# A change to a kernel

A Trainium2 kernel in raw Bass. Each change is traced through the code before it is run; then its result is given, and at the end why.

## The inputs

From the reference program:

~~~python
D_MODEL = 2048
BATCH = 1
SEQ = 256
DEPTH = 1
DEC_BATCH = 8
DEC_SEQ = 4
PAST_LEN = 1024
PAGE_SIZE = 128
HEAD_DIM = 128
A_GROUPS = ((128, 1), (512, 4), (2048, 16))
A_HPG = 2
A_HEADS = A_HPG * len(A_GROUPS)
A_QBLK = 128
B_HEADS = 4
B_BLOCK = 256
B_TOPK = 3
B_QBLK = 128
C_CHUNK = 128
C_GROUPS = 4
C_GROUP_DIM = 128
C_WIDTH = C_GROUPS * C_GROUP_DIM
D_WINDOWS = (2, 4, 8, 16)
D_GROUP_DIM = 128
D_WIDTH = len(D_WINDOWS) * D_GROUP_DIM
D_STATE = max(D_WINDOWS) - 1
D_FF = 5632
CONV_W = 3
REL_BUCKETS = 32
REL_MAX_EXACT = 16
REL_MAX_DIST = 2048
N_BIAS_HEADS = A_HEADS + B_HEADS
N_BRANCH = 4
EPS = 1e-6
NEG = -1e30
A_W = A_HEADS * HEAD_DIM
A_OUT = A_HPG * HEAD_DIM
B_W = B_HEADS * HEAD_DIM
OFF_AQ = 0
OFF_AK = OFF_AQ + A_W
OFF_AV = OFF_AK + A_W
OFF_BQ = OFF_AV + A_W
OFF_BK = OFF_BQ + B_W
OFF_BV = OFF_BK + B_W
OFF_C = OFF_BV + B_W
OFF_D = OFF_C + 2 * C_WIDTH
OFF_G = OFF_D + D_WIDTH
N_IN = OFF_G + N_BRANCH * D_MODEL
~~~

The reference program's inputs, by name, type and shape:

~~~text
x_prompt: float32 [1, 256, 2048]
x_sample: float32 [8, 4, 2048]
cache_win0: float32 [1, 8, 128, 2, 2, 128]
cache_win1: float32 [1, 8, 512, 2, 2, 128]
cache_win2: float32 [1, 8, 1024, 2, 2, 128]
cache_k: float32 [1, 80, 128, 4, 128]
cache_v: float32 [1, 80, 128, 4, 128]
page_table: int32 [8, 8]
state_pool: float32 [1, 8, 15, 512]
state_conv: float32 [1, 8, 2, 11264]
rel_bias_table: float32 [32, 10]
norm_mix_pre: float32 [1, 2048]
w_in: float32 [1, 2048, 13568]
c_ln_g: float32 [1, 512]
c_ws: float32 [1, 4, 128, 128]
c_bs: float32 [1, 4, 128]
d_w: float32 [1, 4, 128, 128]
d_scale: float32 [1, 512]
p_a: float32 [1, 256, 2048]
p_b: float32 [1, 512, 2048]
p_c: float32 [1, 512, 2048]
p_d: float32 [1, 512, 2048]
w_o: float32 [1, 2048, 2048]
norm_mix_post: float32 [1, 2048]
norm_ffn_pre: float32 [1, 2048]
w_up: float32 [1, 2048, 11264]
conv_w: float32 [1, 3, 11264]
conv_b: float32 [1, 11264]
w_down: float32 [1, 5632, 2048]
norm_ffn_post: float32 [1, 2048]
~~~

## The kernel

This version passes the check below. Parts that the changes do not touch are left out, as marked.

~~~python
from contextlib import ExitStack
import numpy as np
import concourse.bass as bass
from concourse import mybir
F32 = mybir.dt.float32
F32R = mybir.dt.float32r
I32 = mybir.dt.int32
ALU = mybir.AluOpType
ACT = mybir.ActivationFunctionType
AX = mybir.AxisListType
P = 128
D_MODEL, KC = 2048, 16
NP_TOK, NB, NT = 256, 8, 4
NS = NB * NT
TOK = NP_TOK + NS
DILATION = (1, 4, 16)
TAPS = 128
A_HEADS, B_HEADS, HPG = 6, 4, 2
N_HEADS = A_HEADS + B_HEADS
PAST, PAGE, NPG = 1024, 128, 8
WIN_LEN = (128, 512, 1024)
# ... lines 22 to 24 left out
D_FF = 5632
# ... lines 26 to 29 left out
Q_A, K_A, V_A, Q_B, K_B, V_B, U_C, V_C, X_D, N_MIX = 0, 6, 12, 18, 22, 26, 30, 34, 38, 42
# ... lines 31 to 33 left out
N_O = 14
SEG = 4
UNIT_COLS = 512
N_RAW, N_SPLIT = 4, 2
U_MIX = 44
U_GATE = U_MIX + 4 * 20
# ... lines 40 to 42 left out
HW = 2 + NP_TOK + NB * (2 + NT)
# ... lines 44 to 47 left out
        self.sem, self.known, self.key = sem, known, key
        self.n, self.round = 0, None
    def step(self, name, by=1):
        self.n += by
        self.known[self.key, name] = (self.n, self.round)
        return by
# ... lines 54 to 59 left out
    def at(self, name, i=None, back=0):
        n, loop = self.known.get((self.key, name), (1, None))
        if loop is None:
            return n
        per = self.known.get((self.key, "per", loop), 0)
        n -= back * per
        assert n >= 0, (self.key, name)
        return n if i is None else i * per + n
# ... lines 68 to 102 left out
def build(nc, known, d, o, ctx):
    def sem(name):
        return ctx.enter_context(nc.semaphore(name))
    base = (nc.sbuf_base + 63) // 32 * 32
    CH = TOK * 4
    R_XN = base
    R_Z = R_XN + 2 * KC * CH
    R_RAW = R_Z + 49152
    R_SPLIT = R_RAW + N_RAW * 8192
    R_M = R_SPLIT + 2 * N_SPLIT * 8192
    R_VTOK = R_M + N_O * CH
    R_U = R_VTOK + 2 * 1280 * 4 + 256
    R_SMALL = R_M + 2 * KC * CH
    assert R_U + 10240 <= R_SMALL
    def sb(name, shape, dt, at):
        return nc.alloc_sbuf_tensor_at(name, shape, dt, offset=at)
    small = [R_SMALL]
    def keep(name, shape, dt=F32):
        n = 4
        for s in shape[1:]:
            n *= s
        at = small[0]
        small[0] += (n + 31) // 32 * 32
        return sb(name, shape, dt, at)
    xn_hi = sb("xn_hi", [P, KC, TOK], F32R, R_XN)
    xn_lo = sb("xn_lo", [P, KC, TOK], F32R, R_XN + KC * CH)
    Z = sb("Z", [P, N_MIX, TOK], F32, R_Z)
    w_raw = [sb(f"w_raw{s}", [P, SEG, UNIT_COLS], F32, R_RAW + 8192 * s) for s in range(N_RAW)]
    w_hi = [sb(f"w_hi{s}", [P, SEG, UNIT_COLS], F32R, R_SPLIT + 8192 * s) for s in range(N_SPLIT)]
# ... lines 132 to 143 stand in the diff
    pooled = sb("pooled", [P, 4, TOK], F32, R_RAW + 13568)
    vn = sb("vn", [P, 4, TOK], F32, R_RAW + 18176)
# ... lines 146 to 170 left out
    O_lo = sb("O_lo", [P, N_O, TOK], F32R, R_Z + N_O * CH)
# ... lines 172 to 174 left out
    M_hi = sb("M_hi", [P, KC, TOK], F32R, R_M)
    M_lo = sb("M_lo", [P, KC, TOK], F32R, R_M + KC * CH)
    m_T = sb("m_T", [P, KC, TOK], F32, R_Z)
# ... lines 178 to 184 stand in the diff
    act_hi = sb("act_hi", [P, 4, TOK], F32R, R_M + 19584)
    act_lo = sb("act_lo", [P, 4, TOK], F32R, R_M + 24192)
# ... lines 187 to 199 stand in the diff
    tab_t = keep("tab_t", [33, NT, N_HEADS, NT])
    tab_all = keep("tab_all", [33, N_HEADS, NT])
    pages = keep("pages", [1, NB * NPG], I32)
# ... lines 203 to 207 left out
    bs_own = keep("bs_own", [1, 4, NB, NT])
    wd = keep("wd", [NS, 4, NB, NT])
    col = keep("col", [P, 16])
# ... lines 211 to 218 stand in the diff
        raise ValueError(f"SBUF: {small[0]} over {nc.sbuf_usable_end}")
    NORM = {"mix_pre": 0, "mix_post": 16, "ffn_pre": 32, "ffn_post": 48, "c_ln": 64, "d_scale": 68}
    ps = nc.alloc_psum_tensor("ps", [P, 8, 512], F32)
    u_dram = nc.dram_tensor("u_dram", [N_HEADS, P, 384], F32)
    x_dram = nc.dram_tensor("x_dram", [P, KC, TOK], F32)
    def view(t, n_part, off, dims):
        a = t[:]
        return bass.AP(a.tensor, a.offset + off, [[a.ap[0][0], n_part]] + dims)
    pe = Count(sem("pe_done"), known, "pe")
    act = Count(sem("act_done"), known, "act")
    dve = Count(sem("dve_done"), known, "dve")
    pool = Count(sem("pool_done"), known, "pool")
# ... lines 231 to 237 stand in the diff
    copied = sem("copied")
    n_stored = [0]
    hi_ready, lo_ready, unit_done = sem("hi_ready"), sem("lo_ready"), sem("unit_done")
    z_copied = sem("z_copied")
    sig_ready, p_used = sem("sig_ready"), sem("p_used")
    merge_step, merged_f, merged_hi, merged_lo = sem("merge_step"), sem("merged_f"), sem("merged_hi"), sem("merged_lo")
    m_copied = sem("m_copied")
# ... lines 245 to 247 left out
    gelu_done, act_f, act_hi_ready, act_ready = sem("gelu_done"), sem("act_f"), sem("act_hi_ready"), sem("act_ready")
    block = ctx.enter_context(nc.Block())
    def store(e, dst, src):
        n_stored[0] += 16
        e.dma_start(dst, src).then_inc(stored, 16)
# ... lines 253 to 261 left out
    def unit_no(u0, per, i, j):
        if isinstance(i, int):
            return u0 + per * i + j, (u0 + per * i + j) // N_RAW, j % N_RAW, j % N_SPLIT
        return i * per + (u0 + j), i * (per // N_RAW) + (u0 + j) // N_RAW, j % N_RAW, j % N_SPLIT
    def ffn_unit(i, j):
        if isinstance(i, int) and i == 0:
            return unit_no(U_FFN, 12, 0, j)
        return unit_no(U_FFN - 4, 12, i, j)
    @block.sync
    def _(sp):
        sp.dma_start(x_nat[:, 0:2, :], d["x_prompt"][0].rearrange("(m p) c -> p m c", p=P)).then_inc(landed["x"], 16)
        sp.dma_start(x_nat[0:NS, 2, :], d["x_sample"].rearrange("n t c -> (n t) c")).then_inc(landed["x"], 16)
        def load(no, src):
            u, _, slot, _ = no
            if not isinstance(u, int) or u >= N_RAW:
                need = u - (N_RAW - 1)
                if not isinstance(need, int):
                    need = sp.snap(sp.to_reg(need))
                    sp.wait_ge(landed["x"], 32)
                sp.wait_ge(lo_ready, need)
            sp.dma_start(w_raw[slot][:, 0:src.shape[1], 0:src.shape[2]], src).then_inc(w_landed[slot], 16)
# ... lines 283 to 285 left out
        def mix_group(i, h, g):
            for j in range(4):
                load(unit_no(4, 8, i, 4 * h + j), rows(w_in, j * 512, SEG, g * UNIT_COLS))
        for j in range(4):
# ... lines 290 to 298 stand in the diff
            for h in range(2):
# ... lines 300 to 304 left out
        def store(dst, src):
            n_stored[0] += 16
            sp.dma_start(dst, src).then_inc(stored, 16)
        for m in range(2):
            sp.wait_ge(act.sem, act.at(("k_tok", m)))
            sp.wait_ge(dve.sem, dve.at(("v_tok", m)))
            for g in range(3):
# ... lines 312 to 314 left out
                dst = o[2 + g][0, 0, t0:t0 + P]
# ... lines 316 to 321 left out
        for g in range(3):
            L = WIN_LEN[g] + (NT if g == 2 else 0)
            dst = o[9 + g][0]
# ... lines 325 to 337 left out
        sp.wait_ge(dve.sem, dve.at(("P", NU - 1)))
# ... lines 339 to 380 left out
        def down(i):
# ... lines 382 to 392 left out
        for c in range(7):
            nk = 13 if c < 2 * FC - 84 else 12
            r = c * TAIL
            for t, rows_out in ((0, o[8][0, 0]), (2, o[16][0].rearrange("n t c -> (n t) c"))):
                k = rows_out.shape[0]
                dst = bass.AP(rows_out.tensor, rows_out.offset + c * P, [[2 * D_FF, k], [7 * P, nk], [1, P]])
                store(dst, tail_rows[r + t:r + t + k, 0:nk, :])
        for m in range(3):
# ... lines 401 to 403 left out
                store(o[0][0, m * P:m * P + P], y_nat[:, m, :])
# ... lines 405 to 411 stand in the diff
        e.memset(ones[:, :], 1.0).then_inc(pool.sem, pool.step("ones"))
# ... lines 413 to 416 left out
        e.memset(tab[32:33, :], NEG).then_inc(pool.sem, pool.step("tab_neg"))
        e.wait_ge(pool.sem, pool.at("tab_neg"))
        e.memset(tab_t[:, :, :, :], 0.0).then_inc(pool.sem, pool.step("tab_t0"))
        e.wait_ge(lo_ready, U_MIX)
# ... lines 421 to 453 left out
        for g in range(3):
            for h in range(HPG):
                src = z_own[:, Q_A + 2 * g + h, :].rearrange("p (n t) -> p n t", t=NT)
# ... lines 457 to 470 left out
        e.wait_ge(dve.sem, dve.at(("ffn_pre", "lo", 3)))
# ... lines 472 to 486 left out
                                  view(H[s], P, HS + NT + k, [[HW, 4], [NT + 2, NB]])).then_inc(tails_put, 1)
# ... lines 488 to 503 stand in the diff
                ("small", spread[:, :], d["c_spread"]),
                ("small", same[:, :], d["c_same"]),
                ("small", rank[:, :], d["c_rank"])):
            e.dma_start(dst, src).then_inc(landed[name], 16)
        def hi(no, k=SEG, n=UNIT_COLS):
            u, r, slot, s = no
            e.wait_ge(w_landed[slot], r * 16 + 16)
            if not isinstance(u, int) or u >= N_SPLIT:
                e.wait_ge(unit_done, u - 1)
            e.activation(w_hi[s][:, 0:k, 0:n], w_raw[slot][:, 0:k, 0:n], ACT.Copy).then_inc(hi_ready, 1)
# ... lines 514 to 522 stand in the diff
        def norm_hi(tag, src, q):
# ... lines 524 to 534 stand in the diff
        e.wait_ge(dve.sem, dve.at(("x_T", KC - 2)))
        e.wait_ge(act.sem, act.at(("x_T", KC - 1)))
# ... lines 537 to 550 stand in the diff
                    hi(unit_no(4, 8, i, 4 * h + j))
                    if j == 1:
                        z_out(i * 2 + h, h, 4, i * 8 + (4 + 4 * h))
        for g in range(2):
            for j in range(4):
                hi(unit_no(36 + 4 * g, 8, 0, j), n=256 if g else UNIT_COLS)
# ... lines 557 to 566 stand in the diff
        e.dma_start(dw[:, :, :], d["d_w"][0].rearrange("g c e -> c g e")).then_inc(landed["dw"], 16)
        e.wait_ge(landed["u"], 16)
        e.dma_start(hist_rows[:, :], d["state_pool"][0].rearrange("n j c -> (n j) c")).then_inc(landed["hist"], 16)
# ... lines 570 to 577 left out
        e.activation(sq_c[:, :, :], vn[:, :, :], ACT.Square).then_inc(act.sem, act.step("xc_sq"))
# ... lines 579 to 609 left out
        with e.Fori(0, NB) as i:
# ... lines 611 to 613 left out
            for b in (0, 2):
                e.wait_ge(pe.sem, pe.at(("kTa", b), i))
                e.activation(kt_a[:, b, :], ps[:, b, :], ACT.Copy).then_inc(act.sem, act.step(("kt_a", b)))
# ... lines 617 to 622 left out
            e.activation(pt_b[0:NS, 8, :], ps[0:NS, 7, 128:144], ACT.Copy).then_inc(act.sem, act.step("pt_b"))
# ... lines 624 to 631 left out
            e.activation(oa[:, :], ps[0:8, 6, 0:256], ACT.Identity, scale=col[0:8, 5:6]).then_inc(act.sem, act.step("oa"))
# ... lines 633 to 652 stand in the diff
        e.dma_start(x1[:, :, :], x_dram.ap()).then_inc(landed["x_back"], 16)
        for c in range(8):
            rows_in = d["state_conv"][0].rearrange("n t c -> (n t) c")
# ... lines 656 to 672 stand in the diff
        root("ffn_pre")
        for q in range(4):
            norm_hi("ffn_pre", xw_b, q)
        def h_out(i, s, done):
            e.wait_ge(unit_done, done)
# ... lines 678 to 680 left out
            src = ps[:, 4 * s:4 * s + 4, :]
            e.activation(H[s][:, :, 2:HS], src[:, :, 0:NP_TOK], ACT.Copy).then_inc(h_copied, 1)
            e.activation(view(H[s], P, HS + 2, [[HW, 4], [NT + 2, NB], [1, NT]]),
                         view(ps, P, 2048 * s + NP_TOK, [[512, 4], [NT, NB], [1, NT]]), ACT.Copy).then_inc(h_copied, 1)
        def act_high(i):
            e.wait_ge(act_f, i)
            e.activation(act_hi[:, :, 0:NP_TOK], hc[0][:, :, 0:NP_TOK], ACT.Copy).then_inc(act_hi_ready, 1)
            e.activation(view(act_hi, P, NP_TOK, [[TOK, 4], [NT, NB], [1, NT]]),
                         view(hc[0], P, HS, [[HW, 4], [NT + 2, NB], [1, NT]]), ACT.Copy).then_inc(act_hi_ready, 1)
# ... lines 690 to 697 stand in the diff
                hi(ffn_unit(i, j))
# ... lines 699 to 707 stand in the diff
            if down:
                hi(ffn_unit(i, 10))
                hi(ffn_unit(i, 11))
        ffn_round(0)
        ffn_round(1)
# ... lines 713 to 720 stand in the diff
        e.wait_ge(pe.sem, pe.at("tailT"))
        e.activation(tail_rows[:, 0:12, :], view(ps, 7 * TAIL, 0, [[P, 12], [1, P]]), ACT.Copy)\
# ... lines 723 to 735 left out
    def _(e):
        def lo(no, k=SEG, n=UNIT_COLS):
            u, _, slot, s = no
            e.wait_ge(hi_ready, u + 1)
            e.tensor_tensor(w_lo[s][:, 0:k, 0:n], w_raw[slot][:, 0:k, 0:n], w_hi[s][:, 0:k, 0:n].bitcast(F32),
                            ALU.subtract).then_inc(lo_ready, 1)
        def variance(tag, bank, n, name):
            e.wait_ge(pe.sem, pe.at(name))
            e.tensor_scalar(stat[:, 0, :], ps[:, bank, 0:TOK], 1.0 / n, EPS, ALU.mult, ALU.add)\
                .then_inc(dve.sem, dve.step((tag, "var")))
        def rstd(tag):
# ... lines 747 to 764 stand in the diff
        e.tensor_copy(view(tab_t, 33, 0, [[4, N_HEADS], [41, NT]]), view(tab, 33, 0, [[1, N_HEADS], [0, NT]]))\
# ... lines 766 to 784 stand in the diff
                lo(unit_no(4, 8, i, j))
# ... lines 786 to 790 left out
        e.wait_ge(lo_ready, U_MIX)
        e.scalar_tensor_tensor(out=vn[:, :, :], in0=view(ps, P, 6 * 512, [[0, 4], [1, TOK]]), scalar=-1.0 / 512,
                               in1=Z[:, V_C:X_D, :], op0=ALU.mult, op1=ALU.add).then_inc(dve.sem, dve.step("xc"))
        e.wait_ge(landed["x_saved"], 16)
        for m in range(3):
            e.wait_ge(pe.sem, pe.at(("tok", 2 * m + 1)))
            n = P if m < 2 else NS
            dst = v_tok[:, m, :] if m < 2 else v_own[:, :]
            e.tensor_copy(dst, view(ps, n, 3 * 512, [[1, 1280]])).then_inc(dve.sem, dve.step(("v_tok", m)))
# ... lines 800 to 832 left out
        sums = [xe_b, xe_a, xe_b, xe_a]
# ... lines 834 to 846 left out
        def logits(k):
            groups, oc, m = units[k]
            ng, nk, h0 = len(groups), (m + 1) * P, groups[0][3]
            n = ng * nk
            e.wait_ge(pe.sem, pe.at(("S", k)))
# ... lines 852 to 856 left out
                                   op0=ALU.mult, op1=ALU.add).then_inc(dve.sem, dve.step(("L", k)))
            e.wait_ge(dve.sem, dve.at(("L", k)))
# ... lines 859 to 868 left out
                .then_inc(dve.sem, dve.step(("P", k)))
# ... lines 870 to 888 left out
        with e.Fori(0, NB) as i:
# ... lines 890 to 941 left out
            e.wait_ge(pe.sem, pe.at("ota", i))
# ... lines 943 to 948 stand in the diff
                            O_hi[:, 7 * h:7 * h + 7, :].bitcast(F32), ALU.subtract)\
                .then_inc(dve.sem, dve.step(("O_lo", h)))
        with e.Fori(0, 4) as i:
            def merge(b):
                e.wait_ge(unit_done, i * 20 + (U_MIX + 5 * b + 5))
                e.wait_ge(sig_ready, i * 4 + (b + 1))
                if b == 0:
                    e.wait_ge(merged_lo, i)
                dst = tmp if b else acc
                e.tensor_tensor(dst[:, :, :], ps[:, 4:8, 0:TOK], sig[:, :, :], ALU.mult).then_inc(p_used, 1)
                if b:
                    e.wait_ge(p_used, i * 4 + (b + 1))
                    if b >= 2:
# ... lines 962 to 987 stand in the diff
            e.tensor_tensor(x1[:, 4 * q:4 * q + 4, :], x1[:, 4 * q:4 * q + 4, :], m_T[:, 4 * q:4 * q + 4, :], ALU.add)\
                .then_inc(dve.sem, dve.step(("x1", q)))
# ... lines 990 to 999 stand in the diff
                e.wait_ge(hist_put, i * 4 + (2 * s + 2))
            base = 12 * s + 6 * (k // 2)
            for tap in range(3):
                for c in (k, k + 1):
                    w = [view(conv, P, i * 4 + (FC * s + c + 88 * r), [[1, 1]]) for r in range(4)]
                    src = H[s][:, c, tap:tap + HW - 2]
                    dst = hc[s][:, c, 0:HW - 2]
                    if tap == 0:
                        e.tensor_scalar(dst, src, w[0], w[3], ALU.mult, ALU.add).then_inc(conv_step, 1)
# ... lines 1009 to 1012 left out
        def product(i):
            e.wait_ge(gelu_done, i)
            e.wait_ge(conv_step, i * 24)
            e.tensor_tensor(hc[0][:, :, 0:HW - 2], hc[0][:, :, 0:HW - 2], hc[1][:, :, 0:HW - 2], ALU.mult)\
                .then_inc(act_f, 1)
        def act_low(i):
            e.wait_ge(act_hi_ready, i * 2)
            e.tensor_tensor(act_lo[:, :, 0:NP_TOK], hc[0][:, :, 0:NP_TOK], act_hi[:, :, 0:NP_TOK].bitcast(F32),
                            ALU.subtract).then_inc(act_ready, 1)
            lo_own = view(act_lo, P, NP_TOK, [[TOK, 4], [NT, NB], [1, NT]])
            hi_own = act_hi[:, :, NP_TOK:TOK].rearrange("p c (n t) -> p c n t", t=NT).bitcast(F32)
            e.tensor_tensor(lo_own, view(hc[0], P, HS, [[HW, 4], [NT + 2, NB], [1, NT]]), hi_own,
                            ALU.subtract).then_inc(act_ready, 1)
        def y_add(i, j, no):
            e.wait_ge(unit_done, no[0] + 1)
            e.wait_ge(y_added, i * 4 + (j - 0))
            e.tensor_tensor(m_T[:, 4 * j:4 * j + 4, :], ps[:, 4 * (j % 2):4 * (j % 2) + 4, 0:TOK],
                            m_T[:, 4 * j:4 * j + 4, :], ALU.add).then_inc(y_added, 1)
        def ffn_round(i):
            fixed = isinstance(i, int)
# ... lines 1033 to 1042 stand in the diff
            if down:
                act_low(i)
            for j in range(3, 7):
                lo(ffn_unit(i, j))
# ... lines 1047 to 1052 stand in the diff
                y_add(i, 0, ffn_unit(i, 8))
                lo(ffn_unit(i, 10))
# ... lines 1055 to 1058 left out
            conv_pair(i, 1, 2)
        ffn_round(0)
# ... lines 1061 to 1072 stand in the diff
        lo(ffn_unit(11, 3))
        y_add(11, 2, ffn_unit(11, 2))
# ... lines 1075 to 1081 stand in the diff
                .then_inc(dve.sem, dve.step(("yf", q)))
        for m in range(3):
# ... lines 1084 to 1087 left out
                .then_inc(dve.sem, dve.step(("y", m)))
    @block.tensor
# ... lines 1090 to 1099 stand in the diff
            u, _, _, s = no
            e.wait_ge(lo_ready, u + 1)
            for r in range(k):
                for c in range(n):
                    dst = ps[:, 4 * side + c, 0:TOK]
                    cols = slice(c * P, c * P + P)
                    e.matmul(dst, w_hi[s][:, r, cols], x_hi[:, k0 + r, :], start=first and r == 0, stop=False)
                    e.matmul(dst, w_hi[s][:, r, cols], x_lo[:, k0 + r, :], start=False, stop=False)
                    mm = e.matmul(dst, w_lo[s][:, r, cols], x_hi[:, k0 + r, :], start=False,
# ... lines 1109 to 1127 stand in the diff
                k = act if c % 2 else dve
                e.wait_ge(k.sem, k.at(("x_T", c - 2)))
            for m in range(3):
# ... lines 1131 to 1144 stand in the diff
                group([unit_no(4, 8, i, 4 * h + j) for j in range(4)], 1 - h)
        e.wait_ge(z_copied, 8)
        group([unit_no(36, 8, 0, j) for j in range(4)], 1)
        e.wait_ge(z_copied, 9)
        group([unit_no(40, 8, 0, j) for j in range(4)], 0, n=2)
# ... lines 1150 to 1219 left out
            mm.then_inc(pe.sem, pe.step(("S", k)))
# ... lines 1221 to 1227 left out
            e.wait_ge(dve.sem, dve.at(("P", k)))
# ... lines 1229 to 1241 left out
        def head_rows(h0, nh, t=None):
# ... lines 1243 to 1260 left out
        with e.Fori(0, NB) as i:
# ... lines 1262 to 1379 left out
            for h in range(2):
# ... lines 1381 to 1410 stand in the diff
                if not fixed or i > 0:
# ... lines 1412 to 1417 stand in the diff
        def down(i, j0):
            e.wait_ge(act_ready, i * 2)
            for j in range(4):
                if j < 2:
                    e.wait_ge(h_copied, i * 4 + (2 * j + 2) if j0 else 44)
# ... lines 1423 to 1429 stand in the diff
            ffn_round(i)
        down(11, 0)
        e.wait_ge(tails_put, 66)
        e.wait_ge(y_added, 4 + 4 * 10 + 4)
        for k in range(13):
            n = 7 * TAIL if k < 12 else 4 * TAIL
# ... lines 1436 to 1442 stand in the diff
            n = P if m < 2 else NS
# ... lines 1444 to 1475 left out
~~~

## The check

Each version is built for the chip and then run in the instruction-level simulator with its race detector on. The run must end, and the outputs must be finite and agree with the reference within bounds. A version can fail by a data race, a semaphore race, a deadlock, NaN or inf, wrong values, a read of memory that it has not written, or a refusal by the build. The simulator fills memory that was never written with NaN and refuses most reads of bytes that still belong to an earlier tile. The race detector takes semaphore waits and drains, with what follows from them, as order. Queue order serves between TensorE's matmuls and transposes, except in the row-tile case below; on another engine it does not order a compute instruction's write after an earlier compute instruction's read, whatever the distance. It also counts as data races, when nothing orders them, two engines on one PSUM bank and 32-partition quadrant, reads included; two matmuls from different row tiles of one tiling mode into one bank and quadrant; and two Pool instructions in which different Q7 cores both read or both write the same 16 partitions, the cores being counted from each operand's start partition. A wait on an engine's compute instruction covers its earlier compute instructions. Most reads of SBUF or PSUM bytes last written under another tensor's name are refused, padding included.

## Change 1, to the kernel above

~~~diff
--- before.py
+++ after.py
@@ -132,12 +132,13 @@
     w_lo = [sb(f"w_lo{s}", [P, SEG, UNIT_COLS], F32R, R_SPLIT + 8192 * (N_SPLIT + s)) for s in range(N_SPLIT)]
     x_nat = sb("x_nat", [P, 3, D_MODEL], F32, R_Z)
     xw = sb("xw", [P, KC, TOK], F32, R_Z + 3 * D_MODEL * 4)
-    sq_a = sb("sq_a", [P, 2, SEG, TOK], F32, R_Z + 3 * D_MODEL * 4)
+    sq_a = sb("sq_a", [P, 4, SEG, TOK], F32, R_Z + 3 * D_MODEL * 4)
     oh_prompt = sb("oh_prompt", [33, 4, 384], F32, R_Z + 3 * D_MODEL * 4 + KC * CH)
     x_T = sb("x_T", [P, KC, TOK], F32, R_M)
     prow = sb("prow", [88, 4, P], F32, R_M + KC * CH)
     nrow = sb("nrow", [72, P], F32, R_M + KC * CH + 2048)
     tabx = sb("tabx", [33, N_HEADS, P], F32, R_M + KC * CH + 2560)
+    urow = sb("urow", [P, 4, 384], F32, R_U)
     U = sb("U", [P, N_HEADS, 256], F32, R_U)
     xe_a = sb("xe_a", [P, 4, XE], F32, R_RAW)
     xe_b = sb("xe_b", [P, 4, XE], F32, R_RAW + 6784)
@@ -178,7 +179,7 @@
     x1 = sb("x1", [P, KC, TOK], F32, R_Z + KC * CH)
     hist_c = sb("hist_c", [P, 2 * FC, 16], F32, R_Z + 2 * KC * CH)
     crow = sb("crow", [P, 11, P], F32, R_Z + 2 * KC * CH + 2 * FC * 64)
-    sq_b = sb("sq_b", [P, 2, SEG, TOK], F32, R_M + 22528)
+    sq_b = sb("sq_b", [P, 4, SEG, TOK], F32, R_XN)
     xw_b = sb("xw_b", [P, KC, TOK], F32, R_M)
     H = [sb(f"H{s}", [P, 4, HW], F32, R_M + 4896 * s) for s in range(2)]
     hc = [sb(f"hc{s}", [P, 4, HW], F32, R_M + 9792 + 4896 * s) for s in range(2)]
@@ -187,13 +188,14 @@
     tails = sb("tails", [P, 2 * FC, TAIL], F32, R_M + 28800)
     tail_rows = sb("tail_rows", [7 * TAIL, 13, P], F32, R_RAW)
     y_nat = sb("y_nat", [P, 3, D_MODEL], F32, R_XN)
-    sq_f = sb("sq_f", [P, 2, SEG, TOK], F32, R_XN + 24576)
+    sq_f = sb("sq_f", [P, 4, SEG, TOK], F32, R_M)
     ident = keep("ident", [P, P])
     ones = keep("ones", [P, P])
     conv = keep("conv", [P, 4, 2 * FC])
     gains = keep("gains", [P, 72])
     stat = keep("stat", [P, 3, TOK])
-    urow = keep("urow", [P, 2, 384])
+    hist_rows = sb("hist_rows", [120, 512], F32, small[0])
+    qpad_b = keep("qpad_b", [P, NB, 64])
     v_own = keep("v_own", [NS, 1280])
     z_own = keep("z_own", [P, 30, NS])
     tab = keep("tab", [33, N_HEADS])
@@ -211,8 +213,6 @@
     win0 = keep("win0", [P, 512])
     qs_b = keep("qs_b", [P, 64])
     qs_a = keep("qs_a", [P, QA])
-    hist_rows = sb("hist_rows", [120, 512], F32, R_SMALL + 512 * 2 + 1408 + 288 + 3 * CH)
-    qpad_b = sb("qpad_b", [P, NB, 64], F32, R_SMALL + 512 * 2 + 1408 + 288 + 3 * CH)
     xd_rows = sb("xd_rows", [NS, 2, 512], F32, small[0])
     small[0] += 4096
     if small[0] > nc.sbuf_usable_end:
@@ -231,7 +231,7 @@
     landed = {k: sem(f"landed_{k}") for k in
               ["prow", "nrow", "tab", "oh_prompt", "x", "u", "x_saved", "hist", "ws", "dw", "small", "pages",
                "oh_sample", "x_back", "crow", "win0"]}
-    u_stored = [sem("u_stored0"), sem("u_stored1")]
+    u_stored = [sem(f"u_stored{s}") for s in range(4)]
     w_landed = [sem(f"w_landed{s}") for s in range(N_RAW)]
     kv_landed = [sem(f"kv_landed{s}") for s in range(6)]
     stored = sem("stored")
@@ -290,9 +290,9 @@
             load(unit_no(0, 8, 0, j), rows(w_in, j * 512, SEG, 0))
         for h in range(N_HEADS):
             sp.wait_ge(act.sem, act.at(("urow", h)))
-            sp.dma_start(u_dram.ap()[h], urow[:, h % 2, :]).then_inc(u_stored[h % 2], 16)
-        for s in range(2):
-            sp.wait_ge(u_stored[s], 16 * N_HEADS // 2)
+            sp.dma_start(u_dram.ap()[h], urow[:, h % 4, :]).then_inc(u_stored[h % 4], 16)
+        for s in range(4):
+            sp.wait_ge(u_stored[s], 16 * len(range(s, N_HEADS, 4)))
         sp.dma_start(U[:, :, :], bass.AP(u_dram.ap().tensor, P - 1, [[383, P], [P * 384, N_HEADS], [1, 256]]))\
             .then_inc(landed["u"], 16)
         with sp.Fori(0, 4) as i:
@@ -405,7 +405,7 @@
             else:
                 store(o[1].rearrange("n t c -> (n t) c"), y_nat[0:NS, 2, :])
         sp.wait_ge(stored, n_stored[0])
-        sp.wait_ge(copied, 16 * 3)
+        sp.wait_ge(copied, 16 * 16)
     @block.gpsimd
     def _(e):
         e.memset(ident[:, :], 0.0).then_inc(pool.sem, pool.step("ident0"))
@@ -488,16 +488,16 @@
     @block.scalar
     def _(e):
         for name, dst, src in (
-                ("prow", prow[:, 0:3, :], d["conv_w"][0].rearrange("w (c p) -> c w p", p=P)),
-                ("prow", prow[:, 3, :], d["conv_b"][0].rearrange("(c p) -> c p", p=P)),
-                ("tab", tab[0:32, :], d["rel_bias_table"]),
-                ("oh_prompt", oh_prompt[:, :, :], d["c_prompt"].rearrange("b (g i) -> b g i", g=4)),
                 ("nrow", nrow[0:16, :], d["norm_mix_pre"][0].rearrange("(c p) -> c p", p=P)),
                 ("nrow", nrow[16:32, :], d["norm_mix_post"][0].rearrange("(c p) -> c p", p=P)),
                 ("nrow", nrow[32:48, :], d["norm_ffn_pre"][0].rearrange("(c p) -> c p", p=P)),
                 ("nrow", nrow[48:64, :], d["norm_ffn_post"][0].rearrange("(c p) -> c p", p=P)),
                 ("nrow", nrow[64:68, :], d["c_ln_g"][0].rearrange("(c p) -> c p", p=P)),
                 ("nrow", nrow[68:72, :], d["d_scale"][0].rearrange("(c p) -> c p", p=P)),
+                ("tab", tab[0:32, :], d["rel_bias_table"]),
+                ("prow", prow[:, 0:3, :], d["conv_w"][0].rearrange("w (c p) -> c w p", p=P)),
+                ("prow", prow[:, 3, :], d["conv_b"][0].rearrange("(c p) -> c p", p=P)),
+                ("oh_prompt", oh_prompt[:, :, :], d["c_prompt"].rearrange("b (g i) -> b g i", g=4)),
                 ("pages", pages[:, :], d["page_table"].rearrange("n q -> (n q)").rearrange("(a m) -> a m", a=1)),
                 ("small", bs[:, :, :], d["c_bs"]),
                 ("small", ramp[:, :], d["c_ramp"].to_broadcast([P, 64])),
@@ -514,9 +514,7 @@
         def squares(tag, src, sq, q, ready):
             for s, v in ready:
                 e.wait_ge(s, v)
-            if q >= 2:
-                e.wait_ge(pe.sem, pe.at((tag, "ss", q - 2)))
-            e.activation(sq[:, q % 2], src[:, 4 * q:4 * q + 4, :], ACT.Square).then_inc(act.sem, act.step((tag, "sq", q)))
+            e.activation(sq[:, q], src[:, 4 * q:4 * q + 4, :], ACT.Square).then_inc(act.sem, act.step((tag, "sq", q)))
         def root(tag):
             e.wait_ge(dve.sem, dve.at((tag, "var")))
             e.activation(stat[:, 1, :], stat[:, 0, :], ACT.Sqrt).then_inc(act.sem, act.step((tag, "sd")))
@@ -524,11 +522,6 @@
             e.wait_ge(dve.sem, dve.at((tag, "w", 4 * q + 3)))
             e.activation(xn_hi[:, 4 * q:4 * q + 4, :], src[:, 4 * q:4 * q + 4, :], ACT.Copy)\
                 .then_inc(act.sem, act.step((tag, "hi", q)))
-        for h in range(N_HEADS):
-            e.wait_ge(pe.sem, pe.at(("urow", h)))
-            if h >= 2:
-                e.wait_ge(u_stored[h % 2], 16 * (h // 2))
-            e.activation(urow[:, h % 2, :], ps[:, h % 4, 0:384], ACT.Copy).then_inc(act.sem, act.step(("urow", h)))
         for c in range(1, KC, 2):
             e.wait_ge(pe.sem, pe.at(("xT", c)))
             e.activation(x_T[:, c, :], ps[:, 5, 0:TOK], ACT.Copy).then_inc(act.sem, act.step(("x_T", c)))
@@ -537,14 +530,29 @@
         e.dma_start(x_dram.ap(), x_T[:, :, :]).then_inc(landed["x_saved"], 16)
         for q in range(4):
             squares("mix_pre", x_T, sq_a, q, [])
+        hi(unit_no(0, 8, 0, 0))
         root("mix_pre")
-        for q in range(4):
+        hi(unit_no(0, 8, 0, 1))
+        def bias_rows(h0, h1):
+            for h in range(h0, h1):
+                e.wait_ge(pe.sem, pe.at(("urow", h)))
+                if h >= 4:
+                    e.wait_ge(u_stored[h % 4], 16 * (h // 4))
+                e.activation(urow[:, h % 4, :], ps[:, 4 + h % 3, 0:384], ACT.Copy)\
+                    .then_inc(act.sem, act.step(("urow", h)))
+        bias_rows(0, 2)
+        norm_hi("mix_pre", xw, 0)
+        bias_rows(2, 3)
+        for q in range(1, 4):
             norm_hi("mix_pre", xw, q)
+        bias_rows(3, 6)
         def z_out(g, side, n, done):
             e.wait_ge(unit_done, done)
             e.activation(Z[:, bass.ds(g * 4, n), :], ps[:, 4 * side:4 * side + n, 0:TOK], ACT.Copy).then_inc(z_copied, 1)
-        for j in range(4):
-            hi(unit_no(0, 8, 0, j))
+        hi(unit_no(0, 8, 0, 2))
+        bias_rows(6, 9)
+        hi(unit_no(0, 8, 0, 3))
+        bias_rows(9, N_HEADS)
         with e.Fori(0, 4) as i:
             for h in range(2):
                 for j in range(4):
@@ -557,10 +565,6 @@
                 if j == 1:
                     z_out(8 + g, g, 4, 36 + 4 * g)
         z_out(10, 0, 2, U_MIX)
-        for g in range(3):
-            first = NT if g < 2 else 0
-            L = WIN_LEN[g] - first
-            e.dma_start(o[9 + g][0, :, 0:L], d[f"cache_win{g}"][0, :, first:WIN_LEN[g]]).then_inc(copied, 16)
         e.wait_ge(unit_done, U_MIX)
         e.dma_start(ws_nat[:, :, :], d["c_ws"][0].rearrange("g t s -> t g s")).then_inc(landed["ws"], 16)
         e.wait_ge(lo_ready, U_MIX)
@@ -633,20 +637,25 @@
         act.end(NB)
         e.wait_ge(pe.sem, pe.at("ota", NB - 1))
         e.wait_ge(dve.sem, dve.at("o_a", NB - 1))
+        for j in range(2):
+            hi(unit_no(U_MIX, 20, 0, j))
         for h in range(2):
             e.activation(O_hi[:, 7 * h:7 * h + 7, :], O[:, 7 * h:7 * h + 7, :], ACT.Copy)\
                 .then_inc(act.sem, act.step(("O_hi", h)))
         with e.Fori(0, 4) as i:
-            hi(unit_no(U_MIX, 20, i, 0))
             for b in range(4):
-                for j in range(1, 4):
+                for j in range(2, 4):
                     hi(unit_no(U_MIX, 20, i, 5 * b + j))
                 hi(unit_no(U_MIX, 20, i, 5 * b + 4), k=P_CHUNKS[b])
-                if b < 3:
-                    hi(unit_no(U_MIX, 20, i, 5 * b + 5))
+                hi(unit_no(U_MIX, 20, i, 5 * b + 5))
                 e.wait_ge(unit_done, i * 20 + (U_MIX + 5 * b + 4))
                 e.wait_ge(p_used, i * 4 + b)
                 e.activation(sig[:, :, :], ps[:, 0:4, 0:TOK], ACT.Sigmoid).then_inc(sig_ready, 1)
+                g, n0, nb = ((1, 0, 2), (2, 0, 1), (2, 1, 1), (0, 0, 2))[b]
+                first = NT if g < 2 else 0
+                e.dma_start(o[9 + g][0, bass.ds(i * 2 + n0, nb), 0:WIN_LEN[g] - first],
+                            d[f"cache_win{g}"][0, bass.ds(i * 2 + n0, nb), first:WIN_LEN[g]]).then_inc(copied, 16)
+                hi(unit_no(U_MIX, 20, i, 5 * b + 6))
             e.wait_ge(merged_f, i + 1)
             e.activation(M_hi[:, bass.ds(i * 4, 4), :], acc[:, :, :], ACT.Copy).then_inc(merged_hi, 1)
         e.wait_ge(merged_lo, 4)
@@ -656,17 +665,14 @@
             e.dma_start(crow[16 * c:16 * c + 16, :, :],
                         bass.AP(rows_in.tensor, rows_in.offset + c * P, [[2 * D_FF, 16], [8 * P, 11], [1, P]]))\
                 .then_inc(landed["crow"], 16)
-        with e.Fori(0, 2) as i:
-            for g in range(2):
-                for j in range(4):
-                    hi(unit_no(U_GATE, 8, i, 4 * g + j))
-                    if g and j == 1:
-                        e.wait_ge(unit_done, i * 8 + (U_GATE + 4))
-                        e.activation(m_T[:, bass.ds(i * 8, 4), :], ps[:, 0:4, 0:TOK], ACT.Copy).then_inc(m_copied, 1)
-            e.wait_ge(unit_done, i * 8 + (U_GATE + 8))
-            e.activation(m_T[:, bass.ds(i * 8 + 4, 4), :], ps[:, 4:8, 0:TOK], ACT.Copy).then_inc(m_copied, 1)
-        for q in range(4):
-            squares("mix_post", m_T, sq_b, q, [(m_copied, 4)])
+        for n in range(2, 18):
+            hi(unit_no(U_GATE, 8, 0, n))
+            if n % 4 == 1:
+                g = n // 4 - 1
+                e.wait_ge(unit_done, U_GATE + 4 * g + 4)
+                e.activation(m_T[:, 4 * g:4 * g + 4, :], ps[:, 4 * (g % 2):4 * (g % 2) + 4, 0:TOK], ACT.Copy)\
+                    .then_inc(m_copied, 1)
+                squares("mix_post", m_T, sq_b, g, [(m_copied, g + 1)])
         root("mix_post")
         for q in range(4):
             squares("ffn_pre", x1, sq_b, q, [(dve.sem, dve.at(("x1", q)))])
@@ -690,8 +696,9 @@
         def ffn_round(i):
             down = not isinstance(i, int) or i > 0
             u0 = ffn_unit(i, 0)[0]
-            hi(ffn_unit(i, 0))
-            hi(ffn_unit(i, 1))
+            if not isinstance(i, int):
+                hi(ffn_unit(i, 0))
+                hi(ffn_unit(i, 1))
             if down:
                 act_high(i)
             for j in range(2, 6):
@@ -699,9 +706,8 @@
             h_out(i, 0, u0 + 4)
             hi(ffn_unit(i, 6))
             hi(ffn_unit(i, 7))
-            if down:
-                hi(ffn_unit(i, 8))
-                hi(ffn_unit(i, 9))
+            for j in (8, 9):
+                hi(ffn_unit(i, j) if down else ffn_unit(1, j - 8))
             h_out(i, 1, u0 + 8)
             e.wait_ge(conv_step, i * 24 + 12)
             e.activation(hc[0][:, :, 0:HW - 2], hc[0][:, :, 0:HW - 2], ACT.Gelu_apprx_tanh).then_inc(gelu_done, 1)
@@ -713,8 +719,8 @@
         with e.Fori(2, 11) as i:
             ffn_round(i)
         hi(ffn_unit(11, 0))
+        act_high(11)
         hi(ffn_unit(11, 1))
-        act_high(11)
         hi(ffn_unit(11, 2))
         hi(ffn_unit(11, 3))
         e.wait_ge(lo_ready, 272)
@@ -747,18 +753,29 @@
             e.wait_ge(act.sem, act.at((tag, "sd")))
             e.reciprocal(stat[:, 2, :], stat[:, 1, :]).then_inc(dve.sem, dve.step((tag, "rstd")))
             e.wait_ge(dve.sem, dve.at((tag, "rstd")))
-        def scaled(tag, dst, src):
+        def scaled(tag, dst, src, q):
             g = NORM[tag]
-            for c in range(KC):
+            for c in range(4 * q, 4 * q + 4):
                 e.scalar_tensor_tensor(out=dst[:, c, :], in0=src[:, c, :], scalar=gains[:, g + c:g + c + 1],
                                        in1=stat[:, 2, :], op0=ALU.mult, op1=ALU.mult)\
                     .then_inc(dve.sem, dve.step((tag, "w", c)))
-        def norm_lo(tag, src):
-            for q in range(4):
-                e.wait_ge(act.sem, act.at((tag, "hi", q)))
-                e.tensor_tensor(xn_lo[:, 4 * q:4 * q + 4, :], src[:, 4 * q:4 * q + 4, :],
-                                xn_hi[:, 4 * q:4 * q + 4, :].bitcast(F32), ALU.subtract)\
-                    .then_inc(dve.sem, dve.step((tag, "lo", q)))
+        def norm_lo(tag, src, q):
+            e.wait_ge(act.sem, act.at((tag, "hi", q)))
+            e.tensor_tensor(xn_lo[:, 4 * q:4 * q + 4, :], src[:, 4 * q:4 * q + 4, :],
+                            xn_hi[:, 4 * q:4 * q + 4, :].bitcast(F32), ALU.subtract)\
+                .then_inc(dve.sem, dve.step((tag, "lo", q)))
+        def norm(tag, dst, src, before):
+            for q in (0, 1):
+                scaled(tag, dst, src, q)
+                before(q)
+                norm_lo(tag, dst, q)
+            for q in (2, 3):
+                scaled(tag, dst, src, q)
+            for q in (2, 3):
+                norm_lo(tag, dst, q)
+        for c in range(0, KC, 2):
+            e.wait_ge(pe.sem, pe.at(("xT", c)))
+            e.tensor_copy(x_T[:, c, :], ps[:, 4, 0:TOK]).then_inc(dve.sem, dve.step(("x_T", c)))
         e.wait_ge(landed["tab"], 16)
         e.wait_ge(pool.sem, pool.at("tab_t0"))
         e.tensor_copy(tabx[:, :, :], view(tab, 33, 0, [[1, N_HEADS], [0, P]])).then_inc(dve.sem, dve.step("tabx"))
@@ -766,19 +783,15 @@
             .then_inc(dve.sem, dve.step("tab_t"))
         e.tensor_copy(tab_all[:, :, :], view(tab, 33, 0, [[1, N_HEADS], [0, NT]]))\
             .then_inc(dve.sem, dve.step("tab_all"))
-        e.wait_ge(pe.sem, pe.at("prowT"))
-        e.tensor_copy(conv[:, :, :], view(ps, P, 7 * 512, [[88, 4], [1, 88]])).then_inc(dve.sem, dve.step("conv"))
         e.wait_ge(pe.sem, pe.at("nrowT"))
         e.tensor_copy(gains[:, :], ps[:, 6, 0:72]).then_inc(dve.sem, dve.step("gains"))
-        for c in range(0, KC, 2):
-            e.wait_ge(pe.sem, pe.at(("xT", c)))
-            e.tensor_copy(x_T[:, c, :], ps[:, 4, 0:TOK]).then_inc(dve.sem, dve.step(("x_T", c)))
         variance("mix_pre", 7, D_MODEL, ("mix_pre", "ss", 3))
+        e.wait_ge(pe.sem, pe.at("prowT"))
+        e.tensor_copy(conv[:, :, :], view(ps, P, 5 * 512, [[88, 4], [1, 88]])).then_inc(dve.sem, dve.step("conv"))
         rstd("mix_pre")
         e.wait_ge(act.sem, act.at(("x_T", KC - 1)))
-        scaled("mix_pre", xw, x_T)
-        norm_lo("mix_pre", xw)
-        for j in range(4):
+        norm("mix_pre", xw, x_T, lambda q: lo(unit_no(0, 8, 0, q)))
+        for j in range(2, 4):
             lo(unit_no(0, 8, 0, j))
         with e.Fori(0, 4) as i:
             for j in range(8):
@@ -943,6 +956,8 @@
             e.tensor_copy(view(O, P, i * NT + NP_TOK, [[TOK, HPG], [1, NT]]),
                           view(ps, P, 5 * 512, [[12, HPG], [1, NT]])).then_inc(dve.sem, dve.step("o_a"))
         dve.end(NB)
+        for j in range(2):
+            lo(unit_no(U_MIX, 20, 0, j))
         for h in range(2):
             e.wait_ge(act.sem, act.at(("O_hi", h)))
             e.tensor_tensor(O_lo[:, 7 * h:7 * h + 7, :], O[:, 7 * h:7 * h + 7, :],
@@ -962,26 +977,26 @@
                         e.wait_ge(merge_step, i * 2 + (b - 1))
                     e.tensor_tensor(acc[:, :, :], acc[:, :, :], tmp[:, :, :], ALU.add)\
                         .then_inc(merge_step if b < 3 else merged_f, 1)
-            lo(unit_no(U_MIX, 20, i, 0))
             for b in range(4):
-                for j in range(1, 4):
+                for j in range(2, 4):
                     lo(unit_no(U_MIX, 20, i, 5 * b + j))
                 lo(unit_no(U_MIX, 20, i, 5 * b + 4), k=P_CHUNKS[b])
-                if b < 3:
-                    lo(unit_no(U_MIX, 20, i, 5 * b + 5))
+                lo(unit_no(U_MIX, 20, i, 5 * b + 5))
                 merge(b)
+                lo(unit_no(U_MIX, 20, i, 5 * b + 6))
             e.wait_ge(merged_hi, i + 1)
             e.tensor_tensor(M_lo[:, bass.ds(i * 4, 4), :], acc[:, :, :], M_hi[:, bass.ds(i * 4, 4), :].bitcast(F32),
                             ALU.subtract).then_inc(merged_lo, 1)
         with e.Fori(0, 2) as i:
-            for j in range(8):
+            for j in range(2, 10):
                 lo(unit_no(U_GATE, 8, i, j))
-        variance("mix_post", 7, D_MODEL, ("mix_post", "ss", 3))
+        variance("mix_post", 3, D_MODEL, ("mix_post", "ss", 3))
         e.wait_ge(pe.sem, pe.at("histc"))
         e.tensor_copy(view(hist_c, P, 0, [[1, 1408]]), view(ps, P, 0, [[1, 1408]])).then_inc(dve.sem, dve.step("hist_c"))
         rstd("mix_post")
         e.wait_ge(m_copied, 4)
-        scaled("mix_post", m_T, m_T)
+        for q in range(4):
+            scaled("mix_post", m_T, m_T, q)
         e.wait_ge(landed["x_back"], 16)
         for q in range(4):
             e.wait_ge(dve.sem, dve.at(("mix_post", "w", 4 * q + 3)))
@@ -990,10 +1005,9 @@
         e.wait_ge(dve.sem, dve.at(("x1", 3)))
         for q in range(4):
             e.memset(m_T[:, 4 * q:4 * q + 4, :], 0.0).then_inc(y_added, 1)
-        variance("ffn_pre", 7, D_MODEL, ("ffn_pre", "ss", 3))
+        variance("ffn_pre", 3, D_MODEL, ("ffn_pre", "ss", 3))
         rstd("ffn_pre")
-        scaled("ffn_pre", xw_b, x1)
-        norm_lo("ffn_pre", xw_b)
+        norm("ffn_pre", xw_b, x1, lambda q: None)
         def conv_pair(i, s, k):
             if k == 0:
                 e.wait_ge(h_copied, i * 4 + (2 * s + 2))
@@ -1033,10 +1047,9 @@
             down, before = not fixed or i > 0, not fixed or i > 1
             if before:
                 y_add(i - 1, 2, ffn_unit(i - 1, 10))
-            lo(ffn_unit(i, 0))
-            if before:
+                lo(ffn_unit(i, 0))
                 y_add(i - 1, 3, ffn_unit(i - 1, 11))
-            lo(ffn_unit(i, 1))
+                lo(ffn_unit(i, 1))
             if down:
                 product(i)
             lo(ffn_unit(i, 2))
@@ -1047,6 +1060,9 @@
             conv_pair(i, 0, 0)
             lo(ffn_unit(i, 7))
             conv_pair(i, 0, 2)
+            if not down:
+                lo(ffn_unit(1, 0))
+                lo(ffn_unit(1, 1))
             if down:
                 lo(ffn_unit(i, 8))
                 lo(ffn_unit(i, 9))
@@ -1061,12 +1077,12 @@
         ffn_round(1)
         with e.Fori(2, 11) as i:
             ffn_round(i)
+        lo(ffn_unit(11, 0))
+        product(11)
         y_add(10, 2, ffn_unit(10, 10))
-        lo(ffn_unit(11, 0))
+        act_low(11)
         y_add(10, 3, ffn_unit(10, 11))
         lo(ffn_unit(11, 1))
-        product(11)
-        act_low(11)
         y_add(11, 0, ffn_unit(11, 0))
         lo(ffn_unit(11, 2))
         y_add(11, 1, ffn_unit(11, 1))
@@ -1075,7 +1091,8 @@
         y_add(11, 3, ffn_unit(11, 3))
         variance("ffn_post", 7, D_MODEL, ("ffn_post", "ss", 3))
         rstd("ffn_post")
-        scaled("ffn_post", m_T, m_T)
+        for q in range(4):
+            scaled("ffn_post", m_T, m_T, q)
         for q in range(4):
             e.wait_ge(dve.sem, dve.at(("ffn_post", "w", 4 * q + 3)))
             e.tensor_tensor(m_T[:, 4 * q:4 * q + 4, :], m_T[:, 4 * q:4 * q + 4, :], x1[:, 4 * q:4 * q + 4, :], ALU.add)\
@@ -1090,10 +1107,10 @@
     def _(e):
         def turn(dst, src, n):
             return e.transpose(dst, src, ident[0:n, 0:n])
-        def sums(tag, sq, q):
+        def sums(tag, sq, q, bank):
             e.wait_ge(act.sem, act.at((tag, "sq", q)))
             for k in range(4):
-                mm = e.matmul(ps[:, 7, 0:TOK], ones[:, :], sq[:, q % 2, k, :], start=q == 0 and k == 0,
+                mm = e.matmul(ps[:, bank, 0:TOK], ones[:, :], sq[:, q, k, :], start=q == 0 and k == 0,
                               stop=q == 3 and k == 3)
             mm.then_inc(pe.sem, pe.step((tag, "ss", q)))
         def unit(no, x_hi, x_lo, k0, side, first, last, k=SEG, n=4):
@@ -1109,19 +1126,6 @@
                                   stop=last and r == k - 1)
             mm.then_inc(unit_done, 1)
         e.wait_ge(pool.sem, pool.at("ident"))
-        e.wait_ge(landed["prow"], 32)
-        for r in range(4):
-            mm = turn(ps[:, 7, 88 * r:88 * r + 88], prow[:, r, :], 88)
-        mm.then_inc(pe.sem, pe.step("prowT"))
-        e.wait_ge(landed["nrow"], 16 * 6)
-        turn(ps[:, 6, 0:72], nrow[:, :], 72).then_inc(pe.sem, pe.step("nrowT"))
-        e.wait_ge(landed["oh_prompt"], 16)
-        e.wait_ge(dve.sem, dve.at("tabx"))
-        for h in range(N_HEADS):
-            if h >= 4:
-                e.wait_ge(act.sem, act.at(("urow", h - 4)))
-            e.matmul(ps[:, h % 4, 0:384], tabx[:, h, :], oh_prompt[:, h // 2 if h < A_HEADS else 3, :],
-                     start=True, stop=True).then_inc(pe.sem, pe.step(("urow", h)))
         e.wait_ge(landed["x"], 32)
         for c in range(KC):
             if c >= 2:
@@ -1131,14 +1135,33 @@
                 n = P if m < 2 else NS
                 mm = turn(ps[:, 4 + c % 2, m * P:m * P + n], x_nat[0:n, m, c * P:c * P + P], n)
             mm.then_inc(pe.sem, pe.step(("xT", c)))
+        def bias_rows(h0, h1):
+            for h in range(h0, h1):
+                if h >= 3:
+                    e.wait_ge(act.sem, act.at(("urow", h - 3)))
+                e.matmul(ps[:, 4 + h % 3, 0:384], tabx[:, h, :], oh_prompt[:, h // 2 if h < A_HEADS else 3, :],
+                         start=True, stop=True).then_inc(pe.sem, pe.step(("urow", h)))
+        e.wait_ge(landed["nrow"], 16 * 6)
+        turn(ps[:, 6, 0:72], nrow[:, :], 72).then_inc(pe.sem, pe.step("nrowT"))
+        for q in range(4):
+            sums("mix_pre", sq_a, q, 7)
+        e.wait_ge(landed["prow"], 32)
+        e.wait_ge(act.sem, act.at(("x_T", KC - 1)))
+        for r in range(4):
+            mm = turn(ps[:, 5, 88 * r:88 * r + 88], prow[:, r, :], 88)
+        mm.then_inc(pe.sem, pe.step("prowT"))
+        e.wait_ge(landed["oh_prompt"], 16)
+        e.wait_ge(dve.sem, dve.at("tabx"))
         e.wait_ge(dve.sem, dve.at("conv"))
-        for q in range(4):
-            sums("mix_pre", sq_a, q)
+        bias_rows(0, 3)
         def group(nos, side, n=4):
             for j, no in enumerate(nos):
                 unit(no, xn_hi, xn_lo, 4 * j, side, j == 0, j == 3, n=n)
-        e.wait_ge(dve.sem, dve.at(("mix_pre", "lo", 3)))
-        group([unit_no(0, 8, 0, j) for j in range(4)], 0)
+        for j in range(4):
+            e.wait_ge(dve.sem, dve.at(("mix_pre", "lo", j)))
+            unit(unit_no(0, 8, 0, j), xn_hi, xn_lo, 4 * j, 0, j == 0, j == 3)
+            bias_rows(3 * j + 3, min(3 * j + 6, N_HEADS))
+        e.wait_ge(act.sem, act.at(("urow", N_HEADS - 1)))
         with e.Fori(0, 4) as i:
             for h in range(2):
                 e.wait_ge(z_copied, i * 2 + h)
@@ -1381,30 +1404,32 @@
                 mm = turn(ps[:, 5, 8 * h:8 * h + 8], oa[:, h * P:h * P + P], 8)
             mm.then_inc(pe.sem, pe.step("ota"))
         pe.end(NB)
-        e.wait_ge(dve.sem, dve.at(("O_lo", 1)))
         with e.Fori(0, 4) as i:
             for b in range(4):
                 e.wait_ge(sig_ready, i * 4 + b)
                 for j in range(4):
                     unit(unit_no(U_MIX, 20, i, 5 * b + j), xn_hi, xn_lo, 4 * j, 0, j == 0, j == 3)
+                e.wait_ge(dve.sem, dve.at(("O_lo", 1)))
                 e.wait_ge(p_used, i * 4 + b)
                 unit(unit_no(U_MIX, 20, i, 5 * b + 4), O_hi, O_lo, O_CHUNK[b], 1, True, True, k=P_CHUNKS[b])
-        e.wait_ge(merged_lo, 4)
         with e.Fori(0, 2) as i:
-            e.wait_ge(m_copied, i * 2)
             for g in range(2):
+                e.wait_ge(m_copied, i * (1 + g))
+                e.wait_ge(*((p_used, 16) if g else (sig_ready, 16)))
                 for j in range(4):
+                    if g == 0 and j % 3 == 0:
+                        e.wait_ge(merged_lo, 4 if j else 3)
                     unit(unit_no(U_GATE, 8, i, 4 * g + j), M_hi, M_lo, 4 * j, g, j == 0, j == 3)
-        e.wait_ge(m_copied, 4)
+        e.wait_ge(m_copied, 3)
         for q in range(4):
-            sums("mix_post", sq_b, q)
+            sums("mix_post", sq_b, q, 3)
         e.wait_ge(landed["crow"], 16 * 8)
         for k in range(11):
             mm = turn(view(ps, P, k * P, [[1, P]]), crow[:, k, :], P)
         mm.then_inc(pe.sem, pe.step("histc"))
         e.wait_ge(dve.sem, dve.at(("mix_post", "var")))
         for q in range(4):
-            sums("ffn_pre", sq_b, q)
+            sums("ffn_pre", sq_b, q, 3)
         def ffn_round(i):
             fixed = isinstance(i, int)
             for s in range(2):
@@ -1412,6 +1437,8 @@
                     e.wait_ge(h_copied, i * 4 - 2 + 2 * s)
                     e.wait_ge(y_added, i * 4 - 1 + s)
                 for j in range(4):
+                    if fixed and i == 0 and s == 0:
+                        e.wait_ge(dve.sem, dve.at(("ffn_pre", "lo", j)))
                     unit(ffn_unit(i, 4 * s + j), xn_hi, xn_lo, 4 * j, s, j == 0, j == 3)
             if not fixed or i > 0:
                 down(i, 8)
@@ -1423,7 +1450,6 @@
                 else:
                     e.wait_ge(y_added, i * 4 + (j - 1))
                 unit(ffn_unit(i, j0 + j), act_hi, act_lo, 0, j % 2, True, True)
-        e.wait_ge(dve.sem, dve.at(("ffn_pre", "lo", 3)))
         ffn_round(0)
         ffn_round(1)
         with e.Fori(2, 11) as i:
@@ -1436,7 +1462,7 @@
             mm = turn(view(ps, n, k * P, [[1, P]]), view(tails, P, k * 7 * TAIL, [[1, n]]), P)
         mm.then_inc(pe.sem, pe.step("tailT"))
         for q in range(4):
-            sums("ffn_post", sq_f, q)
+            sums("ffn_post", sq_f, q, 7)
         e.wait_ge(dve.sem, dve.at(("ffn_post", "var")))
         e.wait_ge(dve.sem, dve.at(("yf", 3)))
         for m in range(3):
~~~

### Trace

1. Hunks in order.
- sq_a, sq_b and sq_f go from 2 to 4 slots; sq_b moves to R_XN and sq_f to R_M.
- urow moves to R_U with 4 slots. hist_rows and qpad_b take its old place.
- u_stored becomes four semaphores. SP stores from `h % 4`. The `copied` wait becomes 256.
- ACT's first DMAs are reordered. `squares` loses its `ss` wait. Bias rows are interleaved with norm_hi and hi in banks 4-6.
- Window copies become 16 DMAs inside the merge loop.
- The hi/lo of U_MIX, gate and FFN units run two units ahead.
- DVE norm is split per quarter. conv now reads bank 5.
- PE start is reordered. The mix_post and ffn_pre sums use bank 3. Waits on O_lo, merged_lo and m_copied move.
- FFN rounds 0 and 1 are re-staged, and the order of round 11 changes on ACT and DVE.

2. Space. TOK = 288, CH = 1152, KC*CH = 18432. sq_a is 4*4*1152 = 18432 bytes at R_Z+24576, ending at 43008 where oh_prompt starts. R_U = R_M + 16128 + 10240 + 256 = R_M+26624; tabx ends at R_M+18432+2560+5120 = 26112, so urow (6144 bytes) touches nothing printed. In the small area urow's 3072 bytes become 2048, and hist_rows and qpad_b are 2048 each. The total shrinks.

3. Does U overwrite urow too early? SP waits `16 * len(range(s, N_HEADS, 4))` = 48, 48, 32, 32, which is every store. ACT at h=4 waits u_stored[0] >= 16 and at h=8 waits 32. The next store on that semaphore is issued only after that ACT write, so no other increment can meet the wait.

4. Start-up banks. Odd x_T columns leave bank 5 through ACT. PE waits `act.at(("x_T", KC - 1))` before prowT writes bank 5. bias_rows(0, 3) write banks 4, 5, 6 after the wait on conv, which covers DVE's x_T copies and gains. At h=3 PE waits urow 0, the last reader of bank 4. Banks 4-7 go to a group only after urow 9.

5. Start-up cycle? ACT: hi 0, root, hi 1, rows 0-1, norm_hi 0, row 2, norm_hi 1-3, rows 3-5, hi 2, rows 6-8, hi 3, row 9. PE: rows 0-2, unit 0, rows 3-5, unit 1, rows 6-8, unit 2, row 9, unit 3. hi 2 needs unit_done 1, after unit 0. Rows 6-8 need unit 1, which needs norm_lo 1 and lo 1, both before scaled(2) on DVE. hi 3 needs unit_done 2. Unit 2 needs lo 2, which needs hi 2. No cycle.

6. xw lies on sq_a. DVE's first `scaled` follows variance, which waits `("mix_pre", "ss", 3)`, PE's last read of sq_a. Safe.

7. Early U_MIX units. hi(44) and hi(45) sit after ACT's waits on ota and o_a; lo(44) waits hi_ready 45. PE's unit 44 writes banks 0-3 only after lo_ready 45, so the loop's ACT and DVE reads are behind it. Can sig be written before O_lo finishes? ACT waits unit_done 48. Unit 46 needs lo_ready 47, which DVE gives after O_lo. Ordered. SP's load order for these slots is in left-out lines, unchanged by the diff.

8. Merge loop numbers. At i=3, b=3, index 20 gives u = 60+64 = 124 = U_GATE, and index 21 gives 125. hi(5b+6) needs unit 5b+4, which waits p_used 4i+b, from an earlier merge. The copies use batches 2i and 2i+1: g=1 both, g=2 one each, g=0 both. That makes 16 DMAs, `16 * 16`.

9. Gate. PE at j=0 waits merged_lo 3 and reads chunks 0-3 of M; at j=3 it waits 4. Side 0 waits sig_ready 16 and m_copied 0 then 1; side 1 waits p_used 16 and m_copied 0 then 2. Sums in bank 3 and histc in banks 0-2 (1408 columns) follow m_copied 3, the copy of the third group out of side 0. sq_b on xn_hi is first written after unit 127, when no mix unit still reads xn_hi. DVE's j = 2..9 over two trips ends at 124+8+9 = 141, matching ACT's n = 17.

10. FFN start. Round 0 units are 140-147. `ffn_unit(1, 0)` gives 136+12 = 148. ACT runs hi 148 and 149 after hi 147, DVE the lo's after conv_pair(0, 0, 2). Round 1 skips both on both engines. Counts agree.

11. Round 11. Units of round 10 are 136+120 = 256 to 267; its down units are 264-267, `unit(ffn_unit(i, j0 + j), act_hi, act_lo, ...)`. Units of round 11 are 268-271, agreeing with the wait on lo_ready 272. ACT now runs `hi(ffn_unit(11, 0))`, `act_high(11)`, `hi(ffn_unit(11, 1))`. What orders act_high's write of act_hi after PE's read in unit 267?
- hi(268) waits `e.wait_ge(unit_done, u - 1)` = 267, meaning units 0-266 are done. Unit 267 is not covered.
- act_high itself waits only `act_f` >= 11.
- hi(269), which waits unit_done 268 and stood before act_high in the old order, now comes after.

12. Can act_f carry the order? DVE now does lo(268), `product(11)`, then y_add(10, 2). lo(268) waits hi_ready 269, which knows unit_done 267. product waits gelu_done 11 and conv_step 264, both from round 10's up-projection work. The wait that covers unit 267 is in `y_add(10, 3, ffn_unit(10, 11))`, unit_done 268, and that is now after product and act_low. Before the change it was ahead of both.
The left-out DVE lines in ffn_round cannot supply it from the next round's y_add: for i=10 that call is the printed tail one. SP and Pool feed nothing into act_high.

13. The same hole on DVE: act_low(11) writes act_lo after y_add(10, 2), which waits unit_done 266+1 = 267, and after act_hi_ready 22. Unit 267 reads act_lo in its second matmul of each triple. This is unordered too.

14. Do the steady rounds have it? For i = 2..10 ACT runs hi(i,0) and hi(i,1) first; the second waits for the last down unit of i-1. In round 1 no earlier down unit exists. Only round 11 is open.

15. sq_f at R_M covers H and hc up to 18432, below act_hi at 19584. Its squares come at the tail, and the relevant lines are partly left out. No fault follows from the printed ones.

16. Weighing. The start-up, merge and gate hunks close on counted waits. The ACT write of act_hi in act_high(11), and the DVE write of act_lo, have no semaphore path from PE's unit 267, which reads both buffers. PE and ACT are independent queues, and the Trainium skill's architecture overview states that engines synchronize only through semaphores. The values may well come out right, but the detector judges order. The forecast is a data race in SBUF on act_hi between unit 267 and act_high(11).

Verdict before the run: it fails with a data race (chance of passing: 6 in 100).

### Result

The version failed with a data race.

~~~text
RaceCondition: Single-core race (core 0)
WRITE(act_hi_119) without proper synchronization with prior op READ(act_hi_119) which is PE instruction #14008, but this WRITE is only synchronized with PE instructions through #13996.
Prior Instruction I-8288 :  PE Matmult out=[dt.float32@ps_set+3584:[[4096, 128], [1, 288]]] in=[dt.float32r@act_hi_119_set:[[1152, 128], [1, 288]], dt.float32r@w_lo1_59_set+384:[[2048, 128], [1, 128]]] start_tensor_calc=False stop_tensor_calc=False tile_size=(128, 128) tile_position=(0, 0) 
Current Instruction I-2301 : ACT Activation wait:S[act_f]>=11 out=[dt.float32r@act_hi_119_set:[[1152, 128], [288, 4], [1, 256]]] in=[dt.float32@hc0_117_set:[[1224, 128], [306, 4], [1, 256]], 0, 1, 0] func=ActivationFunctionType.Copy  update:S[act_hi_ready]++1
~~~

## Trying a fix

Steps 11 to 13 found it: the `act_f` >= 11 write is `act_high(11)`; PE #14008 is unit 267's first-row read (bank 7, `w_lo1`), #13996 unit 266's end. ACT must wait for unit 267; `act_hi_ready` then carries that to `act_low(11)`, curing both buffers.

~~~diff
--- before.py
+++ after.py
@@ -720,4 +720,5 @@
             ffn_round(i)
         hi(ffn_unit(11, 0))
+        e.wait_ge(unit_done, ffn_unit(11, 0)[0])
         act_high(11)
         hi(ffn_unit(11, 1))
~~~

The added wait is `unit_done` >= 268, so unit 267 has finished before `act_hi` is written; `act_low(11)` waits `act_hi_ready` 22 and follows. Unit 267 needs only `y_add(10, 1)`, likely inside round 10, so no cycle appears. Unit 268 still comes after `act_low(11)`, hence after `y_add(10, 2)`. The main risk is a second fault in the tail, where `sq_f` moved, but the `tailT` wait should order it. Chance of passing: 88 in 100.

The patched version passed the check.

The run confirms that a wait for `unit_done` 268 closes the fault under the detector; the patched version was not run on a chip. The patch cures it and keeps the new order, giving up only the overlap of `act_high(11)` and `act_low(11)` with unit 267. The same wait before `product(11)` on DVE would, by the code, also do; it was not run. "Unit 267 needs only `y_add(10, 1)`" is false: it also needs `lo_ready` 268 and `act_ready` 20. The forecast guessed at left-out lines.

## Why change 1 failed

The deciding rule is in the check's wording and in the Trainium skill's architecture overview: engines run in parallel, and only semaphores order them. Before the change, `hi(ffn_unit(11, 1))` stood ahead of `act_high(11)` on ACT, and `y_add(10, 3, ...)` ahead of `product(11)` on DVE; each waited for the last down unit of round 10.

On a chip. A chip could feed new activations into round 10's down product; whether its timing would do so was not run.

The trace in hindsight. Step 11 decided it, and step 12 closed the other route through `act_f`; both findings hold. Step 12's last sentence is too wide: `hi(268)`, ahead of `act_high(11)` on ACT, waits for SP's `w_landed`, but the wait in `load` for that unit is `lo_ready` 265, which does not cover unit 267. Step 2's "touches nothing printed" is too wide: `urow` shares `R_U` with `U`, which step 3 takes up, and also lies under `M_lo`, `act_lo` and `tails`, which are used later.

Step 13's second hazard, on `act_lo`, is real in the failing version: `y_add(10, 2, ...)` waits only for 267. The patched version lacks it, since `act_low(11)` waits for `act_hi_ready` 22, which ACT reaches only after the new wait.

The pass also settles, for the checker, the start-up, merge, gate and `sq_f` doubts. Steps 7, 12 and 15 leaned partly on left-out lines.

To carry over. When code is reordered, as in this unrolled last round, list for each buffer overwrite which wait covered the earlier readers, and check that this wait, or another whose count covers them, still comes before the write. A weight-slot wait of `u - 1` leaves the immediately preceding unit uncovered.
